# A change to a kernel

A Trainium2 kernel in raw Bass. Each change is traced through the code before it is run; then its result is given, and at the end why.

## The inputs

From the reference program:

~~~python
D_MODEL = 1024
BATCH = 1
SEQ = 512
DEPTH = 2
GRID_W = 64
CTX_LEN = 256
EPS = 1e-6
POOL_WINDOWS = (2, 4, 8, 16)
POOL_GROUPS = len(POOL_WINDOWS)
POOL_GROUP_DIM = D_MODEL // 8
POOL_WIDTH = POOL_GROUPS * POOL_GROUP_DIM
SGU_HEADS = 4
SGU_HEAD_DIM = D_MODEL // 8
SGU_WIDTH = SGU_HEADS * SGU_HEAD_DIM
CHUNK = 128
AB_IN = 2 * POOL_WIDTH + 3 * SGU_WIDTH
AB_MIX = POOL_WIDTH + SGU_WIDTH
FNET_HEADS = 4
FNET_HEAD_DIM = D_MODEL // 8
FNET_WIDTH = FNET_HEADS * FNET_HEAD_DIM
MLA_HEADS = 8
QK_NOPE = 64
QK_ROPE = 32
V_DIM = 64
Q_LORA = D_MODEL // 4
KV_LORA = D_MODEL // 8
MLA_WIDTH = MLA_HEADS * V_DIM
CD_IN = 2 * FNET_WIDTH + Q_LORA + KV_LORA + QK_ROPE + MLA_WIDTH
CD_MIX = FNET_WIDTH + MLA_WIDTH
ROPE_AXIS = QK_ROPE // 2
ROPE_BASE = 10000.0
Q_BLOCK = 128
ALPHA = (2 * DEPTH) ** 0.25
BETA = (8 * DEPTH) ** -0.25
N_EVEN = (DEPTH + 1) // 2
N_ODD = DEPTH // 2
CHUNK_2 = 64
HEAD_DIM = 64
N_HEADS_TOTAL = D_MODEL // HEAD_DIM
N_HEADS_B = N_HEADS_TOTAL // 4
def setup_inputs(seed=0):
    out = dict(first_inputs(seed))
    for name, value in second_inputs(seed + 1).items():
        if name != "x":
            out[name + "_2"] = value
    return out
def setup_inputs(seed=0):
    import zlib
    import numpy as np
    out = dict(_drawn_inputs(seed))
    spreads = {}
    factors = {'ctx': 8.0,
     'c_ctx': 5.279,
     'ab_b_mod': 8.0,
     'ab_pool_scale': 8.0,
     'ab_sgu_b': 8.0,
     'cd_b_mod': 8.0,
     'cd_q_norm': 8.0,
     'cd_kv_norm': 8.0,
     'cd_w_q_up': 6.632,
     'diff_lambda_k1_2': 8.0,
     'rel_bias_2': 2.681}
    for name, (base, spread) in spreads.items():
        noise = np.random.default_rng([zlib.crc32(name.encode()), seed]).standard_normal(out[name].shape)
        drawn = base * np.exp(spread * noise) if base else spread * noise
        out[name] = __import__('jax').numpy.asarray(drawn.astype(out[name].dtype))
    for name, factor in factors.items():
        out[name] = (out[name] * factor).astype(out[name].dtype)
    return out
~~~

## The kernel

This version passes the check below. Parts that the changes do not touch are left out, as marked.

~~~python
from contextlib import ExitStack
import math
import numpy as np
import concourse.bass as bass
from concourse import mybir
F32 = mybir.dt.float32
F32R = mybir.dt.float32r
ACT = mybir.ActivationFunctionType
ALU = mybir.AluOpType
AX = mybir.AxisListType
P = 128
D = 1024
KT = D // P
L = 512
LC = 256
LA = L + LC
# ... lines 17 to 31 left out
CW = 256
# ... lines 33 to 38 left out
for _n, _k in VECS:
    VOFF[_n] = sum(k for m, k in VECS[:[n for n, _ in VECS].index(_n)])
NVEC = sum(k for _, k in VECS)
# ... lines 42 to 59 left out
AB_FAST = (3, 8, 9, 4, 5)
AB_ORDER = (((1, "A11", "a"), (6, "S2", "b"), (2, "A12", "a")), ((5, "S1", "c"), (7, "S3", "b"), (3, "S4", "c"), (4, "A22", "b")))
AB_HALF = 384
# ... lines 63 to 76 left out
for _q in range(len(AB_FAST)):
# ... lines 78 to 90 left out
    def mark(self, event):
        self.count += self.step
        self.values[event] = self.count
        return self.sem, self.step
# ... lines 95 to 105 left out
        self.slots, self.at = list(slots), 0
# ... lines 107 to 115 left out
def weight_plan():
# ... lines 117 to 120 left out
    for ch in (6, 0, 7, 1, 2, *AB_FAST):
# ... lines 122 to 197 left out
    at = {letter: iter([step for step in steps if engine in MIX_ENGINES[step[0]].split()]) for letter, steps in mix_streams().items()}
    order = [next(at[letter]) for letter in MIX_LETTERS[engine]]
    assert all(next(rest, None) is None for rest in at.values())
# ... lines 201 to 206 left out
def build(nc, A, out):
# ... lines 208 to 212 left out
    with ctx:
        signals = []
        def signal(name, step=1):
            signals.append(Signal(ctx.enter_context(nc.semaphore(name)), step))
            return signals[-1]
        cols_landed, ident_landed = signal("columns_landed", 16), signal("ident_landed", 16)
        x_landed, ctx_landed = [signal(f"x_landed_{i}", 16) for i in range(NT)], signal("ctx_landed", 16)
        ctx_part_landed = [signal(f"ctx_part_landed_{i}", 16) for i in range(4)]
        raw_landed = [signal(f"raw_landed_{i}", 16) for i in range(2)]
        mod_landed = [signal(f"mod_w_landed_{i}", 16) for i in range(8)]
# ... lines 223 to 229 stand in the diff
        lam_landed, dist_landed = signal("lambda_consts_landed", 16), signal("distances_landed", 16)
        stored = signal("stored", 16)
        psum_full = signal("psum_full")
        w_hi_made, silu_c_made, mod_row_made = signal("w_hi_made"), signal("silu_c_made"), signal("mod_row_made")
        scaled_act, h_hi_made, ab_kept = signal("scaled_by_act"), signal("h_hi_made"), signal("ab_kept")
# ... lines 235 to 245 left out
        scale_made, part_made, h_lo_made = signal("one_plus_scale_made"), signal("scaled_by_dve"), signal("h_lo_made")
# ... lines 247 to 253 left out
        fast_summed, fast_kept, fast_mixed, fast_t = signal("fast_summed"), signal("fast_product_kept"), signal("fast_weights_mixed"), signal("fast_tokens_mixed")
# ... lines 255 to 257 left out
        consts_set, zeroed, pooled = signal("consts_set"), signal("pool_in_zeroed"), signal("pooled")
# ... lines 259 to 294 left out
        ab_stage = sb(stage_scope, "ab_stage", [P, 4 * AB_HALF])
# ... lines 296 to 329 left out
        ctx_scope, ab = ExitStack(), ExitStack()
# ... lines 331 to 342 left out
        inv_cnt = sb(ab, "inv_count", [P, LA])
        pool_w = sb(ab, "pool_w", [P, 4, P])
        u_gated = sb(ab, "u_gated", [P, 4, LA])
        v_norm = sb(ab, "v_norm", [P, 6, BANK])
        t2_scope = ExitStack()
        t2_room = sb(t2_scope, "t2_hi", [P, 4 * AB_HALF], F32R)
# ... lines 349 to 354 stand in the diff
        ab_tail = ExitStack()
        ab_spare = [(sb(ab_tail, "spare_hi", [P, 2048], F32R), sb(ab_tail, "spare_lo", [P, 2048], F32R)) for _ in range(2)]
        ab_g, ab_b = sb(ab_tail, "g_row", [P, D]), sb(ab_tail, "b_row", [P, D])
        ab_tail.close()
# ... lines 359 to 461 left out
        def by_k(room, at, nk=4):
            return room[:, at * AB_HALF:(at + nk) * AB_HALF].rearrange("p (k n) -> p k n", k=nk)
        x_plain = x_first[:, :, :].rearrange("p a b -> p (a b)")
        ab_t_hi = {5: by_k(t_room, 0), 7: by_k(rows_room, 0), 6: by_k(t2_room, 0)}
        ab_t_lo = {5: [by_k(t_room, 4)], 7: [by_k(rows_room, 4)], 6: [by_k(t_room, 8, 2), by_k(rows_room, 8, 2)]}
        ab_t_plain = {5: [by_k(x_plain, 4)], 7: [by_k(rows_plain, 4)], 6: [by_k(x_plain, 8, 2), by_k(rows_plain, 8, 2)]}
        def ab_block(k_half, half_):
            return [t[:, 4 * k_half:4 * k_half + 4, half_ * AB_HALF:(half_ + 1) * AB_HALF] for t in ab_tokens]
        def ab_moving(product, k):
            if product < 5:
                hi, lo = ab_block(*{1: (0, 0), 2: (1, 0), 3: (1, 1), 4: (0, 1)}[product])
# ... lines 473 to 479 left out
        def ab_stages(name):
            i = ("67", "6", "1", "5").index(name)
            return ab_stage[:, i * AB_HALF:(i + 1) * AB_HALF]
        def ab_target(q):
            ch = AB_FAST[q]
            tile, g = silu_ga if ch == 3 else u_gated, 2 * (ch % 2)
            return tile[:, g:g + 2, :].rearrange("p a b -> p (a b)")
        def ab_places(q):
            if AB_FAST[q] in (4, 5):
# ... lines 489 to 505 left out
        fast_ab = [("ab_in", ch) for ch in AB_FAST]
# ... lines 507 to 540 left out
        def rows_of(hd):
            return slice(32 * ROPE_AT[hd % 4], 32 * ROPE_AT[hd % 4] + 32)
# ... lines 543 to 548 left out
        work_order = [("xs", 0, 0), ("xs", 0, 1), ("xc", 0), ("xs", 1, 0), ("xs", 1, 1), ("xs", 2, 0), ("xs", 2, 1), ("xc", 1), ("xs", 3, 0), ("xs", 3, 1), ("xc", 2), ("xc", 3)]
# ... lines 550 to 559 left out
        def work_free(event):
# ... lines 561 to 564 left out
            if was[0] == "stage":
                return fast_summed["ab", len(AB_FAST) - 1, "end"]
# ... lines 567 to 572 left out
            return h_lo_made[was]
# ... lines 574 to 578 left out
        def sync_program(sp):
            loaded = [0]
            def raws_to(end):
                while loaded[0] < min(end + 1, len(PLAN)):
                    c = loaded[0]
                    name, layer, kind, c0, n, _ = PLAN[c]
                    nk, width = shape_of(c)
                    if kind == "rows":
                        src = A[name][layer][c0:c0 + 2 * P, :]
                    elif kind == "latents":
                        src = A[name][layer][c0:c0 + L, LATENTS:LATENTS + LATENT_N]
                    elif kind == "pieces":
                        src = A[name][layer][:, c0[-1][0]:c0[-1][0] + c0[-1][1]]
                    elif name == "ab_w_in":
                        src = None
                    else:
                        src = A[name][layer][:, c0:c0 + n]
                    dst = raw[c % 2][:, 0:nk * width].rearrange("p (k n) -> p k n", k=nk)
                    if c > 1:
                        before = key_of[c - 2]
                        if before[0] == "mod":
                            sp.wait_ge(*psum_full["modp", before[1]])
                        else:
                            sp.wait_ge(*w_lo_made[before])
                    if kind == "pieces" and len(c0) == 2:
                        first_piece = A[name][layer][:, c0[0][0]:c0[0][0] + P]
                        sp.dma_start(dst[:, :, 0:P], first_piece.rearrange("(k p) n -> p k n", p=P)).then_inc(*raw_landed[c % 2].mark(("first", c)))
                        dst = dst[:, :, P:CW]
                    src = A["l_ab_w_in"][c0 // CW].rearrange("p (k n) -> p k n", k=KT) if src is None else src.rearrange("(k p) n -> p k n", p=P)
                    sp.dma_start(dst, src).then_inc(*raw_landed[c % 2].mark(c))
                    loaded[0] += 1
# ... lines 610 to 613 left out
            for p in range(4):
# ... lines 615 to 617 left out
                if p == 0:
                    raws_to(1)
                for c in ((0,), (), (1,), (2, 3))[p]:
                    at = slice(2 * c * LC, (2 * c + 2) * LC)
# ... lines 622 to 628 left out
            def late(m):
                s = m % 3 if m < 12 else 0
                before = 8 + m - (1 if m > 12 else 3)
                sp.wait_ge(*psum_full["modp", before + (before < 20 and not before % 2) if m > 2 else 7])
# ... lines 633 to 640 stand in the diff
            sp.dma_start(pool_w[:, :, :], A["ab_pool_w"][0].rearrange("g c d -> c g d")).then_inc(*pool_w_landed.mark("all"))
            late(3)
            late(4)
            raws_to(4)
            late(5)
            late(6)
            late(7)
# ... lines 648 to 664 stand in the diff
            sp.dma_start(sgu_b[:, :, :], A["ab_sgu_b"][0].partition_broadcast(P)).then_inc(*sgu_b_landed.mark("all"))
            raws_to(CHUNK["ab_out", 0] + 2)
            plain_tokens()
            raws_to(CHUNK["ab_out", 0] + 3)
            sp.wait_ge(*h_lo_made["sgu", 3, 1])
            sp.dma_start(ab_g[:, :], A["ab_ln_g"][0].partition_broadcast(P)).then_inc(*g_row_landed.mark("ab"))
            sp.dma_start(ab_b[:, :], A["ab_ln_b"][0].partition_broadcast(P)).then_inc(*b_row_landed.mark("ab"))
            raws_to(CHUNK["cd_in", 0] + 5)
# ... lines 673 to 678 left out
            for i in range(4):
                if i == 2:
                    raws_to(CHUNK["cd_in", 0] + 6)
# ... lines 682 to 687 left out
            raws_to(CHUNK["cd_in", 0] + 6)
# ... lines 689 to 692 left out
            raws_to(CHUNK["cd", 0] + 5)
            sp.wait_ge(*h_lo_made["attn", NT - 1])
            sp.dma_start(cd_g[:, :], A["cd_ln_g"][0].partition_broadcast(P)).then_inc(*g_row_landed.mark("cd"))
            sp.dma_start(cd_b[:, :], A["cd_ln_b"][0].partition_broadcast(P)).then_inc(*b_row_landed.mark("cd"))
            sp.dma_start(pre_g[:, :], A["ffn1_pre_g_2"][0].partition_broadcast(P)).then_inc(*pre_g_landed.mark("cd"))
            def gains(s, layer):
                g = A["mix_post_g_2"] if s[0] == "mix" else A[f"ffn{s[1]}_post_g_2"]
                sp.dma_start(post_g[:, :], g[layer].partition_broadcast(P)).then_inc(*post_g_landed.mark(s))
                if s[0] == "mix":
                    sp.wait_ge(*psum_full["bv", s, 4 * NT - 1])
                if s != ("ffn", 2, DEPTH - 1):
# ... lines 704 to 706 left out
                    sp.dma_start(pre_g[:, :], after.partition_broadcast(P)).then_inc(*pre_g_landed.mark(s))
            before = None
            for layer in range(DEPTH):
                for s in (("ffn", 1, layer), ("mix", layer), ("ffn", 2, layer)):
                    begin = CHUNK["mix_in", layer, 0] if s[0] == "mix" else CHUNK["gate", s[1], layer, 0]
                    if s[0] == "ffn":
                        raws_to(begin + 4)
                        sp.wait_ge(*residual["scaled", before or "cd", NT - 1])
                        gains(s, layer)
                    if s[0] == "mix":
                        raws_to(begin + 3)
                        sp.wait_ge(*psum_full["y", before, NT - 1])
                        sp.dma_start(band_bias[:, :, :], A["l_band_bias"][layer].rearrange("h q k -> q h k")).then_inc(*band_landed.mark(layer))
                        sp.dma_start(far[:, :], A["l_far_bias"][layer].partition_broadcast(P)).then_inc(*band_landed.mark(layer))
# ... lines 721 to 723 left out
                        raws_to(begin + 4)
                        sp.dma_start(sub_g[:, :], A["diff_subln_g_2"][layer].partition_broadcast(P)).then_inc(*lam_landed.mark(layer))
                        for i, name in enumerate(("q1", "k1", "q2", "k2")):
                            sp.dma_start(lam[:, i, :], A[f"diff_lambda_{name}_2"][layer].partition_broadcast(P)).then_inc(*lam_landed.mark(layer))
                        raws_to(CHUNK[s, 3])
                        sp.wait_ge(*weighed["sum", s, 4 * NT - 1])
                        gains(s, layer)
                    before = s
            raws_to(len(PLAN))
# ... lines 733 to 739 left out
        def tensor_program(pe):
# ... lines 741 to 773 left out
            def mod_product(n, w, b=None):
                event = ("modp", n)
# ... lines 776 to 864 left out
            def values_part(p):
# ... lines 866 to 868 left out
                for k in (2 * p, 2 * p + 1):
                    pe.wait_ge(*h_lo_made["xs", p, k % 2])
# ... lines 871 to 876 left out
            def ctx_values_part(p):
                w = weights(("ab_in", 6))
                pe.wait_ge(*h_lo_made["xc", p])
# ... lines 880 to 959 left out
            def fast_products(q, part):
                key, banks = fast_ab[q], fast_banks.setdefault(q, {})
                for product, name, to in AB_ORDER[part]:
# ... lines 963 to 978 left out
                    if q == 0 and product > 3:
                        pe.wait_ge(*fast_t["ab", "lo", product])
# ... lines 981 to 1027 left out
            def ab_ready(k):
                pe.wait_ge(*h_lo_made[("pool", k, 0) if k < 4 else ("sgu", k - 4, 0)])
# ... lines 1030 to 1050 left out
            pe.wait_ge(*pooled[3])
# ... lines 1052 to 1079 left out
            pe.wait_ge(*h_lo_made["sgu", 3, 1])
# ... lines 1081 to 1116 left out
            pe.wait_ge(*h_lo_made["xo", NT - 1, 1])
            for ch in range(8):
                w = begin(("cd_in", ch))
                if ch == 4:
                    pe.wait_ge(*h_lo_made["ct", NC - 1, 1])
# ... lines 1122 to 1197 left out
            for c in range(2):
                w = begin(("fnet", c))
                if c == 0:
                    pe.wait_ge(*h_lo_made["spec", 3])
# ... lines 1202 to 1259 left out
            def cd_ready(i, k, h):
                if k < 4:
                    if i == 0 and h == 0:
                        pe.wait_ge(*h_lo_made["fnet", k])
                elif k == 4 and h == 0:
                    pe.wait_ge(*h_lo_made["attn", i])
            down("cd", KT, h_hi, h_lo, cd_ready, lambda i: rms_turn("cd", i))
            def first_groups(s, groups, to):
                for half_ in range(2):
                    pe.wait_ge(*h_lo_made["rt", s, 2 * half_ + 1, 1])
# ... lines 1270 to 1281 left out
            def ffn(f, layer, before, more):
# ... lines 1283 to 1292 left out
                for q, key in enumerate(fast_keys(f, layer)):
                    banks = {}
                    for product, name, to in FAST_ORDER:
# ... lines 1296 to 1300 left out
                        elif product == 6:
                            pe.wait_ge(*w_lo_made[key, "S2"])
                            if q == 0:
                                pe.wait_ge(*fast_t["lo", s])
# ... lines 1305 to 1323 left out
            def mixing(layer, before):
# ... lines 1325 to 1341 left out
                def out_ready(i, k, h):
                    if h == 0 and k in (0, 3):
                        pe.wait_ge(*h_lo_made["ot", s, i, k // 3])
                    if h == 0 and k > 4 and i == 0:
                        pe.wait_ge(*h_lo_made["stick", s, k - 5])
                for step in MIX_ORDER["pe"]:
# ... lines 1348 to 1406 left out
                    elif kind == "diff_turn":
                        _, i, h, t = step
                        pe.wait_ge(*weighed["sum", s, i])
# ... lines 1410 to 1489 left out
        def scalar_program(act):
            def spare_free(key):
                s = key[0]
                if s == "ab_out":
                    act.wait_ge(*h_lo_made["pool", 3, 1])
# ... lines 1495 to 1497 left out
                elif s[0] == "mix":
                    act.wait_ge(*h_lo_made["stick", s, 2])
# ... lines 1500 to 1544 left out
            def turn(kind, t, hi, off, scale, shift):
# ... lines 1546 to 1550 left out
                for k in range(4):
                    m = act.activation(wv[:, k, :], src[:, k, :], ACT.Identity, scale=scale[:, k:k + 1], bias=shift[:, k:k + 1])
                    if k == 3:
                        m.then_inc(*scaled_act.mark(event))
                freed[event] = scaled_act[event]
                act.wait_ge(*scaled_act[event])
                act.activation(tokens(hi, slice(0, 4), off, P), wv, ACT.Copy).then_inc(*h_hi_made.mark(event))
                event = (kind, t, 1)
                wv = work_tile(event)[:, :].rearrange("p (k n) -> p k n", k=4)
                act.wait_ge(*part_made["sum", event])
                act.activation(tokens(hi, slice(4, 8), off, P), wv, ACT.Copy).then_inc(*h_hi_made.mark(event))
# ... lines 1562 to 1625 left out
            def features(p):
# ... lines 1627 to 1631 left out
                act.activation(w[:, :], x_turned[:, k, :], ACT.Identity, scale=scale1[:, k, 0:1], bias=mod_ab[:, k, 0:1]).then_inc(*scaled_act.mark(event))
                act.wait_ge(*scaled_act[event])
                act.activation(ab_hi[0][:, k, :], w[:, :], ACT.Copy).then_inc(*h_hi_made.mark(event))
                event = ("xs", p, 1)
                act.wait_ge(*part_made["sum", event])
                act.activation(ab_hi[0][:, k + 1, :], work_tile(event)[:, :], ACT.Copy).then_inc(*h_hi_made.mark(event))
            def ctx_features(p):
# ... lines 1639 to 1645 left out
                m.then_inc(*scaled_act.mark(event))
                act.wait_ge(*scaled_act[event])
# ... lines 1648 to 1660 left out
            def tokens_rounded():
                act.wait_ge(*fast_t["ab", "mixed"])
# ... lines 1663 to 1667 left out
            def last_rounded():
                act.wait_ge(*psum_full["used", ("ab_in", 2)])
                act.activation(ab_block(0, 1)[0], by_k(ab_stage, 0), ACT.Copy).then_inc(*fast_rounded.mark(("ab", 4)))
# ... lines 1671 to 1676 left out
            def first_sums(q):
                key = fast_ab[q]
                act.wait_ge(*fast_first[key])
                hi, _, plain = ab_parts("S12")
                act.activation(hi, plain, ACT.Copy).then_inc(*w_hi_made.mark((key, "S12")))
# ... lines 1682 to 1684 left out
            def fast_first_half(q):
# ... lines 1686 to 1688 left out
                act.wait_ge(*(fast_summed["ab", q - 1, "end"] if q else fast_t["ab", "lo", 4]))
                keep(q, 1, "a", "1")
                act.wait_ge(*fast_mixed[key])
                hi, _, plain = ab_parts("S34")
                act.activation(hi, plain, ACT.Copy).then_inc(*w_hi_made.mark((key, "S34")))
# ... lines 1694 to 1878 left out
            def ffn(f, layer, before, more):
# ... lines 1880 to 1890 left out
                def hi_blocks(key, name):
                    if name == "A1":
                        act.wait_ge(*raw_landed[CHUNK[key] % 2][CHUNK[key]])
                        act.wait_ge(*psum_full["used", slot_before[key]])
                        dst = w_split[slot_of[key]][0][:, 0:2 * L].rearrange("p (k n) -> p k n", k=KT)
                        src = raw[CHUNK[key] % 2][:, :].rearrange("p (k n) -> p k n", k=KT)[:, :, 0:P]
                    else:
                        dst, src = fast_weights(key, "A22")[0], fast_block(key, 1, 1)
                    act.activation(dst, src, ACT.Copy).then_inc(*w_hi_made.mark((key, name)))
                def hi_mixed(key, name):
                    act.wait_ge(*(fast_first if name in ("S1", "S2") else fast_mixed)[key, name])
                    dst, _, src = fast_weights(key, name)
                    act.activation(dst, src, ACT.Copy).then_inc(*w_hi_made.mark((key, name)))
# ... lines 1904 to 1917 left out
                act.wait_ge(*fast_t["mixed", s])
# ... lines 1919 to 1960 left out
            def mixing(layer, before):
                s = ("mix", layer)
                def put(c0, half_, off, n):
                    dst, scale = feature[c0]
# ... lines 1965 to 2070 left out
        def vector_program(dve):
# ... lines 2072 to 2081 left out
            def split_first(key, rest):
                c, at = CHUNK[key], slice(2 * CW, KT * CW) if rest else slice(0, 2 * CW)
# ... lines 2084 to 2092 left out
            def split_piece(c, i):
                key = ("cd", c)
                hi, lo = split_tiles(key)
                at = slice(i * BANK, (i + 1) * BANK)
# ... lines 2097 to 2099 left out
            def split_lo_of(event, o, src, hi):
                dve.wait_ge(*h_hi_made[event])
                dve.tensor_tensor(o, src, hi.bitcast(F32), ALU.subtract).then_inc(*h_lo_made.mark(event))
# ... lines 2103 to 2105 left out
            def mod_turn(n):
                dst, name, ch = mods(n)
# ... lines 2108 to 2111 left out
                out_ = dst[:, 2 * ch:2 * ch + 2, :]
                for j in range(2):
                    m = dve.tensor_reduce(dst[:, 2 * ch + j, :], full(event, P, P * j).rearrange("p (g c) -> p c g", g=4)[:, 0:2, :], AX.X, ALU.add)
                m.then_inc(*mod_made.mark(("sum", n)))
                freed[event] = mod_made["sum", n]
                dve.wait_ge(*mod_made["sum", n])
                dve.tensor_tensor(out_, out_, col(name, 2 * ch, 2).unsqueeze(2).broadcast_to([P, 2, 2]), ALU.add).then_inc(*mod_made.mark(n))
            def late_turns(numbers):
                dst, name, ch = mods(numbers[0])
                n, event = 2 * len(numbers), ("modt", numbers[-1])
                at = slice(2 * ch, 2 * ch + n)
                dve.wait_ge(*psum_full[event])
                for j in range(n):
                    m = dve.tensor_reduce(dst[:, 2 * ch + j, :], full(event, P, P * j).rearrange("p (g c) -> p c g", g=4)[:, 0:2, :], AX.X, ALU.add)
                m.then_inc(*mod_made.mark(("sum", numbers[-1])))
                freed[event] = mod_made["sum", numbers[-1]]
                dve.wait_ge(*mod_made["sum", numbers[-1]])
                dve.tensor_tensor(dst[:, at, :], dst[:, at, :], col(name, 2 * ch, n).unsqueeze(2).broadcast_to([P, n, 2]), ALU.add).then_inc(
                    *mod_made.mark(numbers[-1]))
            def turn(kind, t, hi, lo, off, scale, shift):
# ... lines 2132 to 2138 left out
                m.then_inc(*part_made.mark(("sum", event)))
                freed[event] = part_made["sum", event]
                dve.wait_ge(*part_made["sum", event])
                for h in range(2):
                    event = (kind, t, h)
                    ks = slice(4 * h, 4 * h + 4)
                    split_lo_of(event, tokens(lo, ks, off, P), work_tile(event)[:, :].rearrange("p (k n) -> p k n", k=4), tokens(hi, ks, off, P))
            def layer_norm(s, t, tile, grow, g_row):
# ... lines 2147 to 2157 left out
                for h in range(2):
                    w, sl = work_tile(("lnw", s, t, h)), slice(h * BANK, (h + 1) * BANK)
# ... lines 2160 to 2197 left out
            def turn_lo(s, t):
                for h in range(2):
                    event = ("rt", s, t, h)
                    ks, at = slice(4 * h, 4 * h + 4), slice(t * P, (t + 1) * P)
                    split_lo_of(event, main_lo[:, ks, at], full(event).rearrange("p (k n) -> p k n", k=4), main_hi[:, ks, at])
                    freed[event] = h_lo_made[event]
            def last_add(t):
                dve.wait_ge(*residual["x", LAST, t - 1])
                for h in range(2):
                    sl = slice(h * BANK, (h + 1) * BANK)
# ... lines 2208 to 2211 left out
                for h in range(2):
                    sl = slice(h * BANK, (h + 1) * BANK)
                    dve.scalar_tensor_tensor(out=X[:, t, sl], in0=wide[0][:, sl], scalar=stat("rms", t, 2, 3), in1=X[:, t, sl], op0=ALU.mult,
                                             op1=ALU.add).then_inc(*residual.mark(("x", LAST, t, h)))
            def residual_add(s, t):
# ... lines 2217 to 2220 left out
                if t == 0:
                    dve.wait_ge(*post_g_landed[s])
# ... lines 2223 to 2256 left out
            def features(p):
# ... lines 2258 to 2260 left out
                dve.tensor_scalar(scale1[:, 2 * p:2 * p + 2, :], mod_ab[:, 8 + 2 * p:10 + 2 * p, :], 1.0, None, ALU.add).then_inc(*scale_made.mark(("ab", p)))
                event, k = ("xs", p, 1), 2 * p + 1
# ... lines 2263 to 2266 left out
                dve.tensor_scalar(w[:, :], x_turned[:, k, :], scale1[:, k, 0:1], mod_ab[:, k, 0:1], ALU.mult, ALU.add).then_inc(*part_made.mark(("sum", event)))
                if p == 0:
                    split_first(("ab_in", 6), False)
                dve.wait_ge(*part_made["sum", event])
                for j in range(2):
                    split_lo_of(("xs", p, j), ab_lo[0][:, 2 * p + j, :], work_tile(("xs", p, j))[:, :], ab_hi[0][:, 2 * p + j, :])
                if p == 0:
                    split_first(("ab_in", 0), False)
                    split_first(("ab_in", 6), True)
                    split_first(("ab_in", 0), True)
                for c in ((0,), (), (1,), (2, 3))[p]:
                    event, ks = ("xc", c), slice(2 * c, 2 * c + 2)
                    split_lo_of(event, ab_lo[1][:, ks, :], work_tile(event)[:, :].rearrange("p (k n) -> p k n", k=2), ab_hi[1][:, ks, :])
            for p in range(4):
                features(p)
            def v_norms(t):
                heads = [4 * t + hd for hd in range(4)]
                places = [full(("v", 6 + hd // 2, t), P, hd % 2 * P + v_place(6 + hd // 2, t)) for hd in range(4)]
                dve.wait_ge(*psum_full["v", 7, t])
                for i, ps in zip(heads, places):
                    m = dve.bn_stats(stat("v", i, 0, 6), ps)
                m.then_inc(*v_stats.mark((t, 0)))
                dve.wait_ge(*v_stats[t, 0])
                for i in heads:
                    m = dve.bn_aggr(stat("v", i, 6, 8), stat("v", i, 0, 6))
                m.then_inc(*v_stats.mark((t, 1)))
                dve.wait_ge(*v_stats[t, 1])
                bias_variance(("v", t), v_stat(t, 7), 1.0)
                dve.wait_ge(*rsqrt_made["v", t])
                for hd, i, ps in zip(range(4), heads, places):
                    m = dve.tensor_scalar(v_norm[:, t, hd * P:(hd + 1) * P], ps, stat("v", i, 6, 7), stat("v", i, 8, 9), ALU.subtract, ALU.mult)
                m.then_inc(*v_normed.mark(t))
                freed["v", 6, t] = freed["v", 7, t] = v_normed[t]
            def mix_tokens():
                (t1,), (t3,), t2 = ab_t_plain[5], ab_t_plain[7], ab_t_plain[6]
                b11, b21 = by_k(x_plain, 0), by_k(ab_stage, 0)
                dve.wait_ge(*scaled_act["xs", 3, 0])
                dve.wait_ge(*scaled_act["xc", 3])
                dve.wait_ge(*part_made["sum", ("xs", 3, 1)])
                dve.wait_ge(*h_lo_made["xc", 3])
                for dst, b in ((t1, ab_block(0, 1)), (b11, ab_block(0, 0)), (t3, ab_block(1, 1)), (b21, ab_block(1, 0))):
                    m = dve.tensor_tensor(dst, b[0].bitcast(F32), b[1].bitcast(F32), ALU.add)
                m.then_inc(*fast_t.mark(("ab", "plain")))
                dve.wait_ge(*fast_t["ab", "plain"])
                dve.tensor_tensor(t3, t3, t1, ALU.subtract).then_inc(*fast_t.mark(("ab", "T3")))
                dve.wait_ge(*fast_t["ab", "T3"])
                dve.tensor_tensor(t1, t1, b11, ALU.subtract)
                for i in range(2):
                    at = slice(2 * i, 2 * i + 2)
                    dve.tensor_tensor(t2[i], t3[:, at, :], b11[:, at, :], ALU.add).then_inc(*fast_t.mark(("ab", "T2", i)))
                for i in range(2):
                    at = slice(2 * i, 2 * i + 2)
                    dve.wait_ge(*fast_t["ab", "T2", i])
                    m = dve.tensor_tensor(b21[:, at, :], b21[:, at, :], t2[i], ALU.subtract)
                m.then_inc(*fast_t.mark(("ab", "mixed")))
            def tokens_rest():
                for product in (6, 5, 7):
                    dve.wait_ge(*fast_rounded["ab", product])
                    nk = 4 // len(ab_t_lo[product])
                    for i, (lo, plain) in enumerate(zip(ab_t_lo[product], ab_t_plain[product])):
                        hi = ab_t_hi[product][:, nk * i:nk * i + nk, :]
                        m = dve.tensor_tensor(lo, plain, hi.bitcast(F32), ALU.subtract)
                    m.then_inc(*fast_t.mark(("ab", "lo", product)))
            def last_rest():
                hi, lo = ab_block(0, 1)
                dve.wait_ge(*fast_rounded["ab", 4])
                dve.tensor_tensor(lo, by_k(ab_stage, 0), hi.bitcast(F32), ALU.subtract).then_inc(*fast_t.mark(("ab", "lo", 4)))
# ... lines 2334 to 2345 left out
            def first_rests(q):
                key = fast_ab[q]
                hi, lo, plain = ab_parts("S12")
                dve.wait_ge(*w_hi_made[key, "S12"])
                dve.tensor_tensor(lo, plain, hi.bitcast(F32), ALU.subtract).then_inc(*w_lo_made.mark((key, "S12")))
            def last_parts(q):
# ... lines 2352 to 2361 left out
                hi, lo, plain = ab_parts("S34")
                dve.wait_ge(*w_hi_made[key, "S34"])
                dve.tensor_tensor(lo, plain, hi.bitcast(F32), ALU.subtract).then_inc(*w_lo_made.mark(key))
            def half_sums(q):
                dve.wait_ge(*fast_kept["ab", q, "5"])
                for name in ("6", "5"):
# ... lines 2368 to 2373 stand in the diff
                dve.wait_ge(*psum_full["fast", "ab", q, 3])
                dve.tensor_tensor(ab_places(q)[0], ab_stages("6"), full(event, AB_HALF), ALU.add).then_inc(*fast_summed.mark(("ab", q, "12")))
                freed[event] = fast_summed["ab", q, "12"]
            def last_block(q):
                times = AB_FAST[q] in (4, 5)
# ... lines 2379 to 2383 left out
                if times:
                    rest = ab_target(q)[:, AB_HALF:]
                    dve.wait_ge(*silu_made["fast", "ab", AB_FAST.index(AB_FAST[q] + 4), "rest"])
                    dve.wait_ge(*fast_summed["ab", q, "21"])
                    dve.tensor_tensor(rest, rest, ab_stage[:, AB_HALF:], ALU.mult).then_inc(*fast_summed.mark(("ab", q, "end")))
            def first_block(q):
                event, at = ("fast", "ab", q, "a"), slice(0, AB_HALF)
                dve.wait_ge(*silu_made["fast", "ab", AB_FAST.index(AB_FAST[q] + 4), "first"])
                dve.wait_ge(*psum_full["fast", "ab", q, 2])
                dve.tensor_tensor(ab_target(q)[:, at], ab_target(q)[:, at], full(event, AB_HALF), ALU.mult).then_inc(*fast_summed.mark(("ab", q, "11")))
                freed[event] = fast_summed["ab", q, "11"]
            def fast_first_half(q):
# ... lines 2396 to 2398 left out
                if AB_FAST[q] in (4, 5):
                    first_block(q)
            def fast_second_half(q):
                half_sums(q)
                if q + 1 < len(AB_FAST):
                    first_parts(q + 1)
                middle_blocks(q)
                if q + 1 < len(AB_FAST):
# ... lines 2407 to 2429 left out
            def mid_product(event):
# ... lines 2431 to 2435 left out
                if kind == "pool":
                    dve.scalar_tensor_tensor(out=w, in0=full(event, n), scalar=col("ab_pool_scale", g), in1=silu_ga[:, g, off:off + n],
                                             op0=ALU.mult, op1=ALU.mult).then_inc(*part_made.mark(event))
                    freed[event] = part_made[event]
                    return
                dve.tensor_tensor(w.rearrange("p (q i) -> p q i", i=P), full(event, n).rearrange("p (q i) -> p q i", i=P),
                                  sgu_b[:, g, :].unsqueeze(1).broadcast_to([P, n // P, P]), ALU.add).then_inc(*part_made.mark(("biased", event)))
                freed[event] = part_made["biased", event]
                dve.wait_ge(*part_made["biased", event])
                dve.tensor_tensor(w, w, u_gated[:, g, off:off + n], ALU.mult).then_inc(*part_made.mark(event))
# ... lines 2446 to 2450 left out
            for n, event in enumerate(AB_MID):
                if event == ("sgu", 0, 0):
                    split_at(CHUNK["ab_out", 1])
                    dve.wait_ge(*fast_summed["ab", len(AB_FAST) - 1, "end"])
# ... lines 2455 to 2579 left out
            for hd in range(4):
# ... lines 2581 to 2586 left out
                freed[event] = h_lo_made[event]
# ... lines 2588 to 2595 left out
            def fnet_gate(g):
# ... lines 2597 to 2599 left out
                dve.tensor_tensor(work_tile(event)[:, :], full(event), silu_fg[:, g, :], ALU.mult).then_inc(*part_made.mark(event))
# ... lines 2601 to 2640 left out
            for t in range(NT):
# ... lines 2642 to 2645 left out
                dve.tensor_tensor(wv, full(event).rearrange("p (k n) -> p k n", k=4), silu_dg[:, :, t * P:(t + 1) * P],
                                  ALU.mult).then_inc(*part_made.mark(event))
# ... lines 2648 to 2662 left out
            def ffn(f, layer, before, more):
# ... lines 2664 to 2673 left out
                def mix_tokens():
                    def block(k_half, half_):
                        return [t[:, 4 * k_half:4 * k_half + 4, half_ * quarter:(half_ + 1) * quarter].bitcast(F32) for t in (main_hi, main_lo)]
                    t1, t2, t3, t4 = [t_plain[:, i, :, :] for i in range(4)]
                    b11, b21 = [wide[i][:, :].rearrange("p (k n) -> p k n", k=4) for i in range(2)]
                    dve.wait_ge(*h_lo_made["rt", before, NT - 1, 1])
                    for dst, b in ((t1, block(0, 1)), (b11, block(0, 0)), (t3, block(1, 1)), (b21, block(1, 0))):
                        m = dve.tensor_tensor(dst, b[0], b[1], ALU.add)
                    m.then_inc(*fast_t.mark(("plain", s)))
                    dve.wait_ge(*fast_t["plain", s])
                    dve.tensor_tensor(t3, t3, t1, ALU.subtract).then_inc(*fast_t.mark(("T3", s)))
                    dve.wait_ge(*fast_t["T3", s])
                    dve.tensor_tensor(t1, t1, b11, ALU.subtract)
                    split_at(CHUNK["gate", f, layer, 1])
                    dve.tensor_tensor(t2, t3, b11, ALU.add).then_inc(*fast_t.mark(("T2", s)))
                    dve.wait_ge(*fast_t["T2", s])
                    dve.tensor_tensor(t4, b21, t2, ALU.subtract).then_inc(*fast_t.mark(("mixed", s)))
                def lo_blocks(key, name):
                    dve.wait_ge(*w_hi_made[key, name])
                    if name == "A1":
                        dst, hi = [w_split[slot_of[key]][j][:, 0:2 * L].rearrange("p (k n) -> p k n", k=KT) for j in (1, 0)]
                        src = raw[CHUNK[key] % 2][:, :].rearrange("p (k n) -> p k n", k=KT)[:, :, 0:P]
                    else:
                        hi, dst, _ = fast_weights(key, "A22")
                        src = fast_block(key, 1, 1)
                    dve.tensor_tensor(dst, src, hi.bitcast(F32), ALU.subtract).then_inc(*w_lo_made.mark((key, name)))
                def lo_mixed(key, name):
# ... lines 2701 to 2703 left out
                    hi, lo, plain = fast_weights(key, name)
                    dve.tensor_tensor(lo, plain, hi.bitcast(F32), ALU.subtract).then_inc(*w_lo_made.mark(key if name == "S4" else (key, name)))
# ... lines 2706 to 2754 left out
                def ff_rest(c):
                    dve.wait_ge(*ff_hi_made["ff", s, c])
                    at = slice(2 * c, 2 * c + 2)
# ... lines 2758 to 2765 left out
                m.then_inc(*fast_t.mark(("lo", s)))
# ... lines 2767 to 2797 left out
            def mixing(layer, before):
# ... lines 2799 to 2813 left out
                for step in MIX_ORDER["dve"]:
# ... lines 2815 to 2856 left out
                    elif kind == "diff_scores":
                        _, i, h, t = step
                        width = (t + 1) * P
                        for mp in range(2):
# ... lines 2861 to 2866 left out
                            if mp == 1 and i > 1:
                                dve.wait_ge(*weighed["sum", s, i - 2])
# ... lines 2869 to 2872 left out
                    elif kind == "diff_weights":
# ... lines 2874 to 2884 left out
                        dve.scalar_tensor_tensor(out=w0, in0=w1, scalar=stat("diff", i, 6, 7), in1=w0, op0=ALU.mult,
                                                 op1=ALU.add).then_inc(*weighed.mark(("sum", s, i)))
# ... lines 2887 to 2936 left out
                    elif kind == "assemble_turn":
                        _, t, part = step
                        k0, k1 = ((0, 3), (3, 5))[part]
                        event, n, at = ("ot", s, t, part), k1 - k0, slice(t * P, (t + 1) * P)
                        split_lo_of(event, main_lo[:, k0:k1, at], full(event, n * P).rearrange("p (k n) -> p k n", k=n), main_hi[:, k0:k1, at])
                        freed[event] = h_lo_made[event]
# ... lines 2943 to 2965 left out
        def gpsimd_program(pool):
# ... lines 2967 to 2970 left out
            pool.memset(half[:, :], -0.5).then_inc(*consts_set.mark("half"))
            pool.wait_ge(*consts_set["half"])
            pool.wait_ge(*psum_full["modp", 7])
            pool.memset(pooled_in[:, :, :], 0.0).then_inc(*zeroed.mark("all"))
# ... lines 2975 to 2981 stand in the diff
                src, width, span, side = pooled_in[:, g, :], LA + 3 * HALO, 1, 0
                while span < window:
                    width -= span
                    dst = sums[:, side, :]
                    pool.tensor_tensor(dst[:, 0:width], src[:, 0:width], src[:, span:span + width], ALU.add).then_inc(*pooled.mark(("sum", g, span)))
                    pool.wait_ge(*pooled["sum", g, span])
# ... lines 2988 to 2994 stand in the diff
                i = {"ab_x": 0, "ab_c": 4, "cd": 6}[s] + t
                rsqrt(("ln", s, t), stat("ln", i, 14, 15), stat("ln", i, 13, 14), 1)
            for step, s, t in AB_TAIL:
                if step == "norm":
# ... lines 2999 to 3073 left out
def shape_constants():
# ... lines 3075 to 3100 left out
    k["k_inv_count"] = np.stack(rows)
# ... lines 3102 to 3125 left out
    A = {n: nc.dram_tensor(f"in_{n}", a.shape, mybir.dt.from_np(a.dtype), kind="ExternalInput").ap()
         for n, a in arrays.items()}
# ... lines 3128 to 3131 left out
~~~

## The check

Each version is built for the chip and then run in the instruction-level simulator with its race detector on. The run must end, and the outputs must be finite and agree with the reference within bounds. A version can fail by a data race, a semaphore race, a deadlock, NaN or inf, wrong values, a read of memory that it has not written, or a refusal by the build. The simulator fills memory that was never written with NaN and refuses most reads of bytes that still belong to an earlier tile. The race detector takes semaphore waits and drains, with what follows from them, as order. Queue order serves between TensorE's matmuls and transposes, except in the row-tile case below; on another engine it does not order a compute instruction's write after an earlier compute instruction's read, whatever the distance. It also counts as data races, when nothing orders them, two engines on one PSUM bank and 32-partition quadrant, reads included; two matmuls from different row tiles of one tiling mode into one bank and quadrant; and two Pool instructions in which different Q7 cores both read or both write the same 16 partitions, the cores being counted from each operand's start partition. A wait on an engine's compute instruction covers its earlier compute instructions. Most reads of SBUF or PSUM bytes last written under another tensor's name are refused, padding included.

## Change 1, to the kernel above

~~~diff
--- before.py
+++ after.py
@@ -223,7 +223,7 @@
         late_landed = [signal(f"late_mod_landed_{i}", 16) for i in range(3)]
         pool_w_landed, sgu_w_landed, sgu_b_landed = (signal(f"{n}_landed", 16) for n in ("pool_w", "sgu_w", "sgu_b"))
         pre_g_landed = signal("pre_g_landed", 16)
-        count_landed, post_g_landed = signal("inv_count_landed", 16), signal("post_g_landed", 16)
+        count_landed, post_g_landed = [signal(f"inv_count_landed_{i}", 16) for i in range(2)], signal("post_g_landed", 16)
         g_row_landed, b_row_landed = signal("g_row_landed", 16), signal("b_row_landed", 16)
         dft_d_landed, dft_l_landed, mla_landed = (signal(f"{n}_landed", 16) for n in ("dft_d", "dft_l", "mla"))
         band_landed, stick_landed = signal("band_bias_landed", 16), signal("stick_consts_landed", 16)
@@ -349,6 +349,7 @@
         t2_scope.close()
         sgu_wT = sb(ab, "sgu_wT", [P, 4, P])
         sgu_b = sb(ab, "sgu_b", [P, 4, P])
+        counts_of = [u_gated[:, 3, :] if g % 2 else inv_cnt[:, :] for g in range(4)]
         late_w = [t[:, 0:3, :].rearrange("p a b -> p (a b)")[:, 0:KT * CW].rearrange("p (k n) -> p k n", n=CW) for t in (u_gated, silu_ga)]
         late_w.append(late_sums[:, :, :])
         ab.close()
@@ -633,8 +634,8 @@
                 w, c0 = LATE_MOD[m]
                 sp.dma_start(late_w[s], mod_chunk(w, c0)).then_inc(*late_landed[s].mark(m))
             def inv_count(g):
-                sp.wait_ge(*(pooled[g - 1] if g else psum_full["modp", 8 + 11]))
-                sp.dma_start(inv_cnt[:, :], A["k_inv_count"][g].partition_broadcast(P)).then_inc(*count_landed.mark(g))
+                sp.wait_ge(*(pooled[g - 2] if g > 1 else psum_full["modp", 7 if g else 8 + 11]))
+                sp.dma_start(counts_of[g], A["k_inv_count"][g].partition_broadcast(P)).then_inc(*count_landed[g % 2].mark(g))
             raws_to(3)
             for m in range(3):
                 late(m)
@@ -648,17 +649,17 @@
             raws_to(5)
             for m in range(8, 12):
                 late(m)
+            inv_count(1)
             raws_to(6)
             inv_count(0)
-            for m in range(12, 15):
-                late(m)
+            late(12)
+            late(13)
+            inv_count(2)
+            late(14)
+            inv_count(3)
             raws_to(7)
             late(15)
-            inv_count(1)
-            raws_to(8)
-            inv_count(2)
             raws_to(9)
-            inv_count(3)
             raws_to(CHUNK["ab_out", 0])
             sp.wait_ge(*psum_full["fast", "ab", len(AB_FAST) - 1, 6])
             sp.dma_start(sgu_wT[:, :, :], A["l_sgu_turned"]).then_inc(*sgu_w_landed.mark("all"))
@@ -2368,6 +2369,8 @@
                     dve.tensor_tensor(ab_stages(name), ab_stages(name), ab_stages("1"), ALU.add).then_inc(*fast_summed.mark(("ab", q, "half", name)))
             def middle_blocks(q):
                 dve.wait_ge(*fast_summed["ab", q, "half", "5"])
+                if AB_FAST[q] == 9:
+                    dve.wait_ge(*pooled[3])
                 dve.wait_ge(*fast_kept["ab", q, "67"])
                 dve.tensor_tensor(ab_places(q)[2], ab_stages("5"), ab_stages("67"), ALU.add).then_inc(*fast_summed.mark(("ab", q, "22")))
                 event = ("fast", "ab", q, "c")
@@ -2975,7 +2978,7 @@
             for t in (step[1] for step in AB_STEPS if step[0] == "vn"):
                 rsqrt(("v", t), v_stat(t, 8), v_stat(t, 7), 4)
             for g, window in enumerate(POOL_WINDOWS):
-                pool.wait_ge(*count_landed[g])
+                pool.wait_ge(*count_landed[g % 2][g])
                 pool.wait_ge(*ab_kept["ab", 1, 1, 1])
                 if g:
                     pool.wait_ge(*pooled[g - 1])
@@ -2988,7 +2991,7 @@
                     src, side, span = dst, 1 - side, 2 * span
                 for r, (off, n) in enumerate(RANGES):
                     o, a = PAD_OFF[r] - window // 2, pooled_in[:, g, PAD_OFF[r]:PAD_OFF[r] + n]
-                    pool.tensor_tensor(src[:, o:o + n], src[:, o:o + n], inv_cnt[:, off:off + n], ALU.mult).then_inc(*pooled.mark(("mean", g, r)))
+                    pool.tensor_tensor(src[:, o:o + n], src[:, o:o + n], counts_of[g][:, off:off + n], ALU.mult).then_inc(*pooled.mark(("mean", g, r)))
                     pool.wait_ge(*pooled["mean", g, r])
                     pool.tensor_tensor(a, src[:, o:o + n], a, ALU.subtract).then_inc(*pooled.mark(g))
             def ln_deviation(s, t):
~~~

### Trace

1. Hunks in order.
 - `count_landed` becomes a list of two semaphores, stepping 16.
 - `counts_of` is added: even g uses `inv_cnt[:, :]`, odd g uses `u_gated[:, 3, :]`, both [128, 768] fp32.
 - `inv_count(g)` gets new waits, a new destination and a new semaphore.
 - The sync queue is reordered: count 1 goes before `raws_to(6)`, count 2 after `late(13)`, count 3 after `late(14)`; the separate `raws_to(8)` goes.
 - `middle_blocks` gains a wait on `pooled[3]` when `AB_FAST[q] == 9`, that is q = 2.
 - Pool waits on `count_landed[g % 2][g]` and multiplies by `counts_of[g]`.

2. Semaphore values. Signal 0 is marked at g = 0 (16) and g = 2 (32); signal 1 at g = 1 (16) and g = 3 (32). Could two DMAs in flight on one semaphore meet a wait early? Count 2 is issued after `pooled[0]`, and Pool reaches that mark only after its wait for 16 on signal 0. Count 3 is issued after `pooled[1]`, which follows Pool's wait for 16 on signal 1. At most one DMA per semaphore is open. Counts 0 and 1 can be in flight together, and they have separate semaphores. This matches the Trainium skill's DMA page, which asks for one semaphore per in-flight slot because only the full 16 means landed data.

3. Overwriting a count still being read. Count 2 rewrites `inv_cnt`, read by g = 0. `pooled.mark(g)` runs once per range, so `pooled[0]` is the value of the last subtract; each mean multiply is waited on with `pool.wait_ge(*pooled["mean", g, r])` before its subtract. All reads are over by then. Count 3 rewrites `u_gated[:, 3, :]` after `pooled[1]`, by the same reasoning. The old code waited on `pooled[g - 1]`; `pooled[g - 2]` is right for two buffers.

4. First write of `u_gated[:, 3, :]`. Does a late weight share these bytes? `late_w[0]` flattens `u_gated[:, 0:3, :]` to 2304 columns and takes KT*CW = 2048, ending inside group 2. Group 3 starts at flat column 2304, so there is no overlap.
 Could an earlier scope's tile still live there? The explicit wait is `psum_full["modp", 7]`, the one `late(0)` uses for the same tensor. Moreover, count 1 stands after `late(11)`: 8 + 11 - 3 = 16, even and below 20, so sync has waited on modp 17. It also stands after `raws_to(5)`, with waits on earlier `w_lo_made` events if the plan follows the printed channel order. Those cover the DVE features and, through `w_hi_made`, earlier ACT work. The allocation lines themselves are left out; the printed waits are ample.

5. Reads. Pool reads `counts_of[1]` under the name `u_gated`, written by the DMA under that name, 768 columns in full. `off:off + n` runs over the same range as for `inv_cnt`, of the same width. Both operands are SBUF fp32, legal on Pool. Each core reads its own partitions, as before.

6. Does Pool's first use of `sums` lose a wait? Count 0 keeps its wait on modp 19, the last product in slot 2 (`late_sums`, m = 11), and Pool waits on count 0 before touching anything at g = 0. Order there is unchanged.

7. Later writers of `u_gated[:, 3, :]`. `ab_target` gives channel 8 groups 0 and 1, channel 9 groups 2 and 3, channel 4 groups 0 and 1, channel 5 groups 2 and 3. The first writer is therefore q = 2. Its flat target has 1536 columns in four blocks of 384: 11 at 0, 12 at 384, 21 at 768, 22 at 1152. Group 3 holds 21 and 22.
 `half_sums(2)` writes only stages 6 and 5 of `ab_stage`; `middle_blocks` writes `ab_places(q)[0]`, block 12, after the new wait. Is block 12 in group 3? The products show the orientation: A12 multiplies tokens (1, 0), so the first index is the channel half and the second the token half; 12 is channel half 0, tokens 384:768, in group 2. `ab_places` itself is partly left out, but `first_block` at 0:384 agrees with this layout. Block 22, `ab_places(q)[2]`, is written after `dve.wait_ge(*pooled[3])`, and block 21 is by its dependence on stage 67 and the event order a later DVE write. ACT's silu of the rest follows the DVE sums. Both Pool readers, g = 1 and g = 3, are covered by `pooled[3]`.

8. Does the DVE wait close a cycle? At q = 2, `pooled[3]` needs count 3. Count 3 is issued before `raws_to(7)`. Reading PLAN as 6, 0, 7, 1, 2, 3, 8, 9, 4, 5 makes chunk 7 the weights of channel 9, so q = 2 cannot start until count 3 has been issued. From there Pool needs only its own instructions, the landed counts and `ab_kept["ab", 1, 1, 1]`. No later DVE work is in that chain.

9. Does sync block something Pool needs? `late(14)` now waits behind `pooled[0]`, and chunk 7 and `late(15)` behind `pooled[1]`. Those need the `vn` square roots and the kept output of channel 1. The plan order places channels 7 and 1 before channel 2 and the fast channels, with their weights loaded by chunk 3. The hazard would be modp 22 standing in the PE stream ahead of channel 7 or 1, or a DVE late turn on it ahead of `v_norms`. AB_STEPS is left out. Known facts: `late(12)` already follows `raws_to(6)`, which waits for channel 2's split, and `late(13)` waits on modp 20, so modp 22 comes two late products further on, near channel 2 or the first fast product. `late(15)` already stood behind channel 3's finished split, which needs q = 0's first product. No printed line shows a cycle.

10. Late weights against channel 8. Slot 0 is still filled by `late(12)` to `late(15)` with their modp waits unchanged (17, 20, 21, 22); delaying them moves the products later in time but not in PE order. Dropping `raws_to(8)` loses no wait: chunk 8 is loaded by `raws_to(9)` under its own `w_lo_made` wait.

11. Weighing. The riskiest new access is the odd count in `u_gated[:, 3, :]`, which block 22 of channel 9 would overwrite; `dve.wait_ge(*pooled[3])` closes it, and the DMA side is closed by `pooled[1]`. The residual doubt is a deadlock through `late(14)` behind `pooled[0]`, resting on unprinted step order. The forecast is a pass.

Verdict before the run: it passes the check (chance of passing: 77 in 100).

### Result

The version passed the check. It also gave the right result on a Trainium2 chip.

## Why change 1 passed

A near version failed with a semaphore race:

~~~text
SemaphoreRace: SP (I-120) increments semaphore 128:inv_count_landed from 48 to 64 and is not ordered after Pool (I-28573)'s wait for it >= 48, which can be met by SP (I-116) (incremented it to 48) and also by this update: on hardware the wait may pass after either.
~~~

From that version to this one (the hunks that bear on the fault; 3 others are left out):

~~~diff
--- before.py
+++ after.py
@@ -224,5 +224,5 @@
         pool_w_landed, sgu_w_landed, sgu_b_landed = (signal(f"{n}_landed", 16) for n in ("pool_w", "sgu_w", "sgu_b"))
         pre_g_landed = signal("pre_g_landed", 16)
-        count_landed, post_g_landed = signal("inv_count_landed", 16), signal("post_g_landed", 16)
+        count_landed, post_g_landed = [signal(f"inv_count_landed_{i}", 16) for i in range(2)], signal("post_g_landed", 16)
         g_row_landed, b_row_landed = signal("g_row_landed", 16), signal("b_row_landed", 16)
         dft_d_landed, dft_l_landed, mla_landed = (signal(f"{n}_landed", 16) for n in ("dft_d", "dft_l", "mla"))
@@ -636,5 +636,5 @@
             def inv_count(g):
                 sp.wait_ge(*(pooled[g - 2] if g > 1 else psum_full["modp", 7 if g else 8 + 11]))
-                sp.dma_start(counts_of[g], A["k_inv_count"][g].partition_broadcast(P)).then_inc(*count_landed.mark(g))
+                sp.dma_start(counts_of[g], A["k_inv_count"][g].partition_broadcast(P)).then_inc(*count_landed[g % 2].mark(g))
             raws_to(3)
             for m in range(3):
@@ -2985,5 +2979,5 @@
                 rsqrt(("v", t), v_stat(t, 8), v_stat(t, 7), 4)
             for g, window in enumerate(POOL_WINDOWS):
-                pool.wait_ge(*count_landed[g])
+                pool.wait_ge(*count_landed[g % 2][g])
                 pool.wait_ge(*ab_kept["ab", 1, 1, 1])
                 if g:
~~~

The likeliest place to break was the run-ahead of the count loads. `sp.wait_ge(*(pooled[g - 2] if g > 1 else ...))` lets count 3 be issued once `pooled[1]` is reached, before Pool has waited for count 2.

The near version had one `count_landed`. Three hunks between the two versions are left out, so its sync order is not printed; if it marks counts 1, 0, 2, 3 as this version does, the values are 16, 32, 48, 64, and the message's 48 and 64 fit. On that order Pool's wait for 48 (g = 2) could be met by count 2 (SP I-116) or by count 3 (SP I-120, 48 to 64). The message names exactly this pair. The deciding rule is the message's: an increment that a wait did not count but that could also meet it must be ordered after the wait, or after the increments that the wait counted; count 3's is ordered after neither. The Trainium skill's DMA page agrees: two DMAs in flight on one semaphore can satisfy a wait before the first has fully landed.

`count_landed[g % 2].mark(g)` and `pool.wait_ge(*count_landed[g % 2][g])` split the counts. Semaphore 0 goes 16 (g = 0), 32 (g = 2); semaphore 1 goes 16 (g = 1), 32 (g = 3). Count 2 follows `pooled[0]`, hence Pool's wait for 16 on semaphore 0; count 3 follows `pooled[1]`, hence its wait for 16 on semaphore 1. The waits for 32 have no later increment. This version also gave the right result on the chip; no chip run of the near version is shown.

The trace in hindsight. The forecast was right. Step 2 decided it: "At most one DMA per semaphore is open" is what the near version lacked. Step 11 instead named block 22 of channel 9 over `u_gated[:, 3, :]` as the riskiest access; `dve.wait_ge(*pooled[3])` orders it, and no run without that wait is shown. The pass settles step 9's doubt about a deadlock through `late(14)` behind `pooled[0]`. Steps 4, 7, 8, 9 and 10 lean in part on left-out lines: the earlier holder of `u_gated`, most of `ab_places`, the body of the plan, AB_STEPS and the PE order. Step 6's tie between `sums` and `late_sums` is also unprinted.

To carry over. When loads that signal completion are allowed to run one further ahead, check for each semaphore that every increment is ordered after the consumer's wait for the previous value or after the increments that this wait counted, and give loads that can be in flight together separate semaphores where a wait has to count one of them and not the other.
